# A change to a kernel

A Trainium2 kernel in raw Bass. Each change is traced through the code before it is run; then its result is given, and at the end why.

## The inputs

From the reference program:

~~~python
D_MODEL = 1024
BATCH = 1
SEQ = 256
DEPTH = 2
N_EVEN = (DEPTH + 1) // 2
N_ODD = DEPTH // 2
NORM_EPS = 1e-6
HEAD_DIM = 64
ROPE_DIM = HEAD_DIM // 4
ROPE_THETA = 500000.0
MASK_NEG = -1e30
RWKV_HEADS = 8
RWKV_WIDTH = RWKV_HEADS * HEAD_DIM
RWKV_DECAY_RANK = 32
RWKV_A_RANK = 32
RWKV_GATE_RANK = 96
RWKV_GN_EPS = 64e-5
RWKV_COLS = 3 * RWKV_WIDTH + RWKV_DECAY_RANK + RWKV_A_RANK + RWKV_GATE_RANK
RWKV_SPLITS = [RWKV_WIDTH, 2 * RWKV_WIDTH, 3 * RWKV_WIDTH, 3 * RWKV_WIDTH + RWKV_DECAY_RANK, 3 * RWKV_WIDTH + RWKV_DECAY_RANK + RWKV_A_RANK]
NSA_Q_HEADS = 8
NSA_KV_HEADS = 2
NSA_GROUP = NSA_Q_HEADS // NSA_KV_HEADS
NSA_WIDTH = NSA_Q_HEADS * HEAD_DIM
NSA_KV_WIDTH = NSA_KV_HEADS * HEAD_DIM
NSA_COLS = NSA_WIDTH + 6 * NSA_KV_WIDTH + 3 * NSA_Q_HEADS
NSA_SPLITS = [NSA_WIDTH + i * NSA_KV_WIDTH for i in range(7)]
CMP_BLOCK = 32
CMP_STRIDE = 16
CMP_HIDDEN = 2 * HEAD_DIM
SLC_BLOCK = 64
SLC_TOPN = 16
SLC_Q_CHUNK = 64
WINDOW = 512
WIN_BLOCK = 128
~~~

The reference program's inputs, by name, type and shape:

~~~text
x: float32 [1, 256, 1024]
norm_mix: float32 [2, 1024]
norm_ffn: float32 [2, 1024]
norm_final: float32 [1024]
hyb_w_in: float32 [1, 1024, 3000]
hyb_w_out: float32 [1, 1024, 1024]
rwkv_mu: float32 [1, 1696]
rwkv_w0: float32 [1, 512]
rwkv_w_up: float32 [1, 32, 512]
rwkv_a0: float32 [1, 512]
rwkv_a_up: float32 [1, 32, 512]
rwkv_g_up: float32 [1, 96, 512]
rwkv_k_k: float32 [1, 512]
rwkv_k_a: float32 [1, 512]
rwkv_r_k: float32 [1, 8, 64]
rwkv_gn_w: float32 [1, 512]
rwkv_gn_b: float32 [1, 512]
nsa_pe_k: float32 [1, 32, 64]
nsa_w1_k: float32 [1, 2048, 128]
nsa_b1_k: float32 [1, 128]
nsa_w2_k: float32 [1, 128, 64]
nsa_pe_v: float32 [1, 32, 64]
nsa_w1_v: float32 [1, 2048, 128]
nsa_b1_v: float32 [1, 128]
nsa_w2_v: float32 [1, 128, 64]
ssm_w_in: float32 [1, 1024, 5152]
ssm_conv_w: float32 [1, 4, 3072]
ssm_conv_b: float32 [1, 3072]
ssm_dt_bias: float32 [1, 32]
ssm_a_log: float32 [1, 32]
ssm_d: float32 [1, 32]
ssm_norm_w: float32 [1, 2048]
ssm_w_out: float32 [1, 2048, 1024]
moe_wg: float32 [2, 1024, 4]
moe_bg: float32 [2, 4]
moe_we: float32 [2, 1024, 32]
moe_be: float32 [2, 32]
moe_w_gate: float32 [2, 32, 1024, 512]
moe_w_up: float32 [2, 32, 1024, 512]
moe_w_down: float32 [2, 32, 512, 1024]
~~~

## The kernel

This version passes the check below. Parts that the changes do not touch are left out, as marked.

~~~python
import math
import numpy as np
import concourse.bass as bass
from concourse import mybir
from contextlib import ExitStack
F32 = mybir.dt.float32
F32R = mybir.dt.float32r
U32 = mybir.dt.uint32
I32 = mybir.dt.int32
ALU = mybir.AluOpType
ACT = mybir.ActivationFunctionType
AX = mybir.AxisListType
P = 128
D = 1024
SEQ = 256
HALVES = SEQ // P
KD = D // P
BANK = 512
NEG = -1e30
HEADS, HD = 8, 64
RW = HEADS * HD
W_RANK, A_RANK, G_RANK = 32, 32, 96
RWKV_COLS = 3 * RW + W_RANK + A_RANK + G_RANK
KV = 2
GQ = HEADS // KV
# ... lines 26 to 29 left out
NCMP, CBLK, CSTR = 15, 32, 16
# ... lines 31 to 33 left out
GROUPS = 4
# ... lines 35 to 39 left out
CAP, CAP_S = 64, 32
# ... lines 41 to 44 left out
FIXED = -(-NSLOT // CHUNKS)
BIG = 10
OVER = FIXED + 16
OVER_RING = 2
FIRST_KEY = 16384.0
def columns(spec):
    at, out = 0, {}
    for name, n in spec:
        out[name] = (at, n)
# ... lines 54 to 66 stand in the diff
                       ("ssm_d", DI // P), ("ssm_norm", DI // P),
                       ("rb0", 1), ("rb1", 1)])
ROWS, NROWS = columns([("mix0", D), ("ffn0", D), ("mix1", D), ("ffn1", D), ("final", D), ("gn_w", RW),
                       ("gn_b", RW), ("dt_bias", MH), ("a_log", MH)])
def shape_tables():
    c = np.zeros((P, NCONST), np.float32)
    def put(name, v):
        at, n = CONST[name]
        c[:, at:at + n] = v.reshape(P, n)
    i = np.arange(P)
    put("ident", np.eye(P))
    put("before", (i[:, None] < i[None, :]).astype(np.float32))
    put("upto", (i[:, None] <= i[None, :]).astype(np.float32))
    put("ones", np.ones((P, P)))
    head = np.arange(HEADS)
    put("headones", (i[:, None] // HD == np.arange(2)[None, :]).astype(np.float32))
    put("headsum", np.stack([head[None, :] == 2 * m + i[:, None] // HD for m in range(4)], 1).astype(np.float32))
    spread = np.zeros((P, 4, P), np.float32)
    for m in range(4):
        spread[:HEADS, m, :] = head[:, None] == 2 * m + i[None, :] // HD
    put("headspread", spread)
    loc, pos = i[:, None] % CHK, np.arange(CHK)
    put("ident64", (loc == pos[None, :]).astype(np.float32))
    put("strict_upto", np.concatenate([loc < pos[None, :], loc <= pos[None, :]], 1).astype(np.float32))
    put("slots", np.tile(np.arange(P) % CAP, (P, 1)))
    put("slots_s", np.tile(np.arange(P) % CAP_S, (P, 1)))
    e = np.arange(EXPERTS)
    put("key", np.tile(np.maximum(FIXED - e, 0) * FIRST_KEY - e, (P, 1)))
    put("scankeep", np.tile((np.arange(SEQ) % CHK != 0), (P, 1)))
    put("causal", np.concatenate([np.zeros((P, P)), np.where(i[None, :] <= i[:, None], 0, NEG)], 1))
    tok = i[:, None] + P * np.arange(HALVES)[None, :]
    end = np.arange(NCMP) * CSTR + CBLK - 1
    put("cmpok", (end[None, None, :] <= tok[:, :, None]).astype(np.float32))
    inv = np.power(np.float32(500000.0), -np.arange(ROPE_HALF, dtype=np.float32) * np.float32(2.0 / 16))
    ang = tok[:, :, None].astype(np.float32) * inv
    put("cos", np.cos(ang)), put("sin", np.sin(ang))
    cang = np.zeros((P, ROPE_HALF), np.float32)
    cang[:NCMP] = end[:, None].astype(np.float32) * inv
    put("ccos", np.cos(cang)), put("csin", np.sin(cang))
# ... lines 106 to 111 stand in the diff
    def __init__(self, key, new):
        self.key, self.n, self.new = key, 0, new
    def one(self, mark=None):
        self.n += 1
        if mark is not None:
            assert mark not in self.new, mark
            self.new[mark] = (self.key, self.n)
        return 1
def build(nc, a, known, new):
    ctx = ExitStack()
    sem = lambda name: ctx.enter_context(nc.semaphore(name))
    pe_done, act_done, dve_done, pool_done = sem("pe_done"), sem("act_done"), sem("dve_done"), sem("pool_done")
    sems = {"pe": pe_done, "act": act_done, "dve": dve_done, "pool": pool_done}
    E = {k: Count(k, new) for k in sems}
    PE, AC, DV, PO = E["pe"], E["act"], E["dve"], E["pool"]
    def at(*mark):
        who, n = known.get(mark, ("pe", 1))
        return sems[who], n
# ... lines 130 to 132 left out
    bank = [ctx.enter_context(nc.psum_tensor(f"bank{i}", [P, BANK], F32)) for i in range(4)]
# ... lines 134 to 137 left out
    def C(name, rows=P):
        o, n = CONST[name]
        return cst[0:rows, o:o + n] if o < SHARED else cst_hyb[0:rows, o - SHARED:o - SHARED + n]
    def FT(name, rows=P):
        o, n = FEAT[name]
        return feat[0:rows, o:o + n]
    def row_src(name):
        o, n = ROWS[name]
        return a["rows"][0:1, o:o + n].to_broadcast([P, n])
    turn = {"n": {}, "at": {}, "last": [None] * 8}
    def take(pe, *job, pool=tuple(range(8))):
        n = turn["n"].get(pool, 0)
        turn["n"][pool] = n + 1
        b = pool[n % len(pool)]
        if turn["last"][b] is not None:
            pe.wait_ge(*at("read", *turn["last"][b]))
        turn["last"][b] = job
        new[("bank",) + job] = ("pe", b)
        return bank[b]
    def bank_of(*job):
        return bank[known.get(("bank",) + job, ("pe", 0))[1]]
# ... lines 159 to 172 left out
    def norm_act(act, tag, junk, ss, std):
        from_sums = tag in ("mix1", "final")
        for t in (1, 0) if from_sums else (0, 1):
# ... lines 176 to 181 left out
            nc.scalar.activation(std[:, t:t + 1], ss[:, t:t + 1], ACT.Sqrt, scale=1.0 / D, bias=eps_n[:, 0:1]).then_inc(
                act_done, AC.one(("std", tag, t)))
    def norm_dve(dve, tag, std, rstd, hg, turns=True):
# ... lines 185 to 194 left out
        for t in range(HALVES):
# ... lines 196 to 200 left out
            if turns:
                nc.vector.tensor_scalar(diag[:, t, :], C("ident"), rstd[:, t:t + 1], None, ALU.mult).then_inc(
# ... lines 203 to 215 left out
    def turn_act(act, tag, dst, tiles):
        for t in range(HALVES):
            for q in range(tiles // 4):
                act.wait_ge(*at("turn", tag, t, q))
                nc.scalar.copy(dst[:, 4 * q:4 * q + 4, t * P:(t + 1) * P],
                               bank_of("turn", tag, t, q)[:, :].rearrange("p (k t) -> p k t", k=4)).then_inc(
                    act_done, AC.one(("read", "turn", tag, t, q)))
    s_ld = {n: sem("ld_" + n) for n in ("x", "small", "gain", "w0", "w1", "w2", "par", "nsaw", "wj", "out", "rw", "ident")}
# ... lines 224 to 248 left out
    ux = Area(AREA)("ux", [P, HALVES, KD, P])
# ... lines 250 to 253 left out
    hg_, uT_ = hg_("hg", [P, HALVES, D]), uT_("uT", [P, KD, SEQ])
# ... lines 255 to 272 left out
    wdt = Area(moe.at)("wdt", [P, KD, MH])
    sel = moe("sel", [P, HALVES, 2, CAP])
    gain = Area(moe.at + 4 * 2 * KD * CAP_S)("gain", [P, D])
    xg = moe("xg", [P, 2, KD, CAP])
    selw = moe("selw", [P, HALVES, 2, P])
    selT = moe("selT", [P, 2, SEQ])
    rw = Area(moe.at)("rw", [P, KD, LW])
# ... lines 280 to 303 left out
    def chunk_at(n):
        s, i = divmod(n, CHUNKS)
# ... lines 306 to 321 left out
    def main_piece(layer, s, c):
        n = unit_of(s, c)
        landed, count = LANDED[layer, n]
        return n % NSLOT, raw_main[landed], count
    hyb = Area(AREA)
    R4 = lambda name: hyb(name, [P, 4, SEQ])
    nsac = hyb("nsac", [P, HALVES, 4 * HD])
    zlo, lo3 = hyb("zlo", [P, 2, SEQ + 1]), hyb("lo3", [P, 2, SEQ])
# ... lines 330 to 336 stand in the diff
    par = hyb("par", [P, 4 * RW])
    hyb_fed = int((hyb.at - 2 * 4 * RW - AREA) // SLOT_BYTES)
    rn = hyb("rn", [HEADS, SEQ])
    rkw = hyb("rkw", [P, 4, 2])
    qT = hyb("qT", [P, 4, SEQ])
    kT = hyb("kT", [P, 2, KV, SEQ])
    cmpv = hyb("cmpv", [NCMP, KV, HD])
    kcT = hyb("kcT", [P, KV, NCMP])
    cpen = hyb("cpen", [P, HALVES, NCMP])
    pc = hyb("pc", [P, 2, HALVES, 4, NCMP])
# ... lines 347 to 362 left out
    zz = hyb("zz", [P, 12, SEQ])
    gate = hyb("gate", [P, HALVES, RW])
    uT = hyb("uT", [P, KD, SEQ])
    qk = hyb("qk", [P, HALVES, 2 * HEADS, HD])
    bon = hyb("bon", [P, HALVES, HEADS])
    st8 = hyb("st8", [P, HALVES, HEADS])
    hyb_half = hyb.slots()
    mixr = hyb("mixr", [P, HALVES, RW])
# ... lines 371 to 376 stand in the diff
    w1 = front[:, :].rearrange("p (l m) -> p l m", m=P)
    ar = front[:, 0:2 * D].rearrange("p (c x s) -> p c x s", c=4, x=2)
    vt = front[:, 2 * D:3 * D].rearrange("p (t d) -> p t d", t=HALVES)
    kt = front[:, 3 * D:4 * D].rearrange("p (t d) -> p t d", t=HALVES)
    pre = flat(uT[:, 0:4, :], "k", "t").rearrange("p (t d) -> p t d", t=HALVES)
    SL = HALVES * HEADS
    ring_ = flat(wr[:, :, :, :], "g", "k", "n")
    akr, xr_, wu = (ring_[:, 2 * D * i:2 * D * (i + 1)].rearrange("p (n x s) -> p n x s", n=SL, x=2) for i in range(3))
# ... lines 385 to 394 left out
    S = dd[:, :, :].rearrange("p j (c s) -> p j c s", c=4)
# ... lines 396 to 400 left out
    pcT = flat(mixr[0:NCMP, :, :], "t", "d").rearrange("p (n s) -> p n s", s=P)
# ... lines 402 to 412 left out
    UNITS = [(t, br, g) for t in range(HALVES) for br in range(2) for g in range(KV)]
# ... lines 414 to 417 left out
    at64 = lambda q: slice(CHK * q, CHK * q + CHK)
    head = lambda e, c: slice((2 * c + e) * HD, (2 * c + e + 1) * HD)
    chunk = lambda t, q: slice(t * P + CHK * q, t * P + CHK * (q + 1))
    tok = lambda t: slice(t * P, (t + 1) * P)
    with nc.Block(name="hyb", no_gpsimd_drain=True) as block:
        @block.sync
        def _(sp):
# ... lines 425 to 443 left out
            for x, n in enumerate("kv"):
                load(sp, "nsaw", w1[HD * x:HD * x + HD, :, :], a["nsa_w1_" + n][0].rearrange("(l d) m -> d l m", d=HD))
# ... lines 446 to 464 left out
        def _(dve):
# ... lines 466 to 471 left out
            def shifted(g, j):
# ... lines 473 to 476 left out
                for c in (c0, c0 + 1):
                    go(V.scalar_tensor_tensor(out=zz[:, c, :], in0=zz[:, c, :], scalar=FT("mu")[:, c:c + 1],
                                              in1=z[:, c, 1:SEQ + 1], op0=ALU.mult, op1=ALU.add), "zz", c)
            def shifted_lo(i, n, mu):
                dve.wait_ge(*at("read", "lo", i))
                did(V.tensor_tensor(lo3[0:n, i, :], zlo[0:n, i, 0:SEQ], zlo[0:n, i, 1:SEQ + 1], ALU.subtract))
                go(V.scalar_tensor_tensor(out=lo3[0:n, i, :], in0=lo3[0:n, i, :], scalar=FT(mu, n),
# ... lines 484 to 491 left out
            def scores(i):
# ... lines 493 to 496 left out
                mask = C("causal")[:, P:2 * P] if t == 0 else C("causal")
# ... lines 498 to 516 left out
            def compressed_turned(t):
                if t:
                    dve.wait_ge(*at("oc", 0))
                for e in range(2):
                    dve.wait_ge(*at("pcT", t, e))
                    go(V.tensor_copy(pcT[:, 4 * e:4 * e + 4, :],
                                     bank_of("pcT", t, e)[0:NCMP, :].rearrange("p (n s) -> p n s", n=4)),
                       "read", "pcT", t, e)
            nc.vector.memset(eps_n[:, 0:1], 1e-6)
            nc.vector.memset(eps_n[:, 1:2], GN_EPS)
# ... lines 527 to 532 stand in the diff
            norm_dve(dve, "mix0", std, rstd, u)
            dve.wait_ge(s_ld["small"], 48)
            ok = C("cmpok").rearrange("p (t n) -> p t n", t=HALVES)
            go(V.tensor_scalar(cpen[:, :, :], ok, 1.0, 1e30, ALU.subtract, ALU.mult))
            did(V.tensor_tensor(rkw[:, :, :], rep(C("headones"), 4), rep(FT("r_k"), 2, 2), ALU.mult), "rkw")
            dve.wait_ge(*at("read", "nsa", 1, 1))
            trig = [rep(C(n).rearrange("p (t d) -> p t d", t=HALVES), 2 * HEADS, 2) for n in ("cos", "sin")]
            rope(qk[:, :, :, :], *trig,
                 [rp[:, i].rearrange("p t (n d) -> p t n d", d=ROPE_HALF) for i in range(4)], "rope")
            dve.wait_ge(s_ld["nsaw"], 16 * 6)
            dve.wait_ge(*at("read", "cT"))
            for g in range(KV):
                for half in range(2):
                    go(V.tensor_tensor(blk[:, 16 * half:16 * half + 16, g * NCMP:(g + 1) * NCMP],
                                       cT[:, g, 16 * half:16 * half + 16 * NCMP].rearrange("d (n b) -> d b n", b=16),
                                       rep(pe_[:, 16 * half:16 * half + 16], NCMP, 2), ALU.add), "blk", g, half)
# ... lines 549 to 551 left out
            for x in range(2):
                dve.wait_ge(*at("hsg", x))
                go(V.tensor_tensor(hid[:, x, :], hid[:, x, :], hsg[:, x, :], ALU.mult), "hid", x)
            shifted(NK, 1)
            dve.wait_ge(dve_done, DV.n)
            go(V.tensor_tensor(kk[:, :, :], k4, rep(FT("k_k"), SEQ, 2), ALU.mult))
            dve.wait_ge(*at("cmp"))
            go(V.tensor_copy(cmpk[:, :, :, :], rep(bank_of("cmp")[0:NCMP, 0:2 * HD].rearrange(
                "p (g d) -> p g d", g=KV), 2, 2)))
            did(V.tensor_copy(cmpv[:, :, :], bank_of("cmp")[0:NCMP, 2 * HD:4 * HD].rearrange("p (g d) -> p g d", g=KV)),
                "read", "cmp")
            ctrig = [rep(C(n, NCMP), 2 * KV) for n in ("ccos", "csin")]
            rope(cmpk[:, :, :, :].rearrange("p g x d -> p (g x) d"), *ctrig,
                 [crp[:, i, :].rearrange("p (n d) -> p n d", d=ROPE_HALF) for i in range(4)], "crope")
            for c in range(4):
                dve.wait_ge(*at("dcy", c))
                go(V.tensor_tensor_scan(cum[:, c, :], C("scankeep"), dcy[:, c, :], 0.0, ALU.mult, ALU.add))
# ... lines 569 to 573 left out
            go(V.tensor_copy(kcT[:, :, :], bank_of("kcT")[:, 0:KV * NCMP].rearrange("p (g n) -> p g n", g=KV)),
# ... lines 575 to 577 left out
            did(V.scalar_tensor_tensor(out=kp[:, :, :], in0=amt[:, :, :], scalar=-1.0, in1=rep(FT("k_a"), SEQ, 2),
# ... lines 579 to 585 left out
            for e in range(2):
                dve.wait_ge(*at("sc", e))
                for t in range(HALVES):
                    go(V.scalar_tensor_tensor(out=pc[:, e, t], in0=bank_of("sc", e)[
                        :, 4 * NCMP * t:4 * NCMP * (t + 1)].rearrange("p (m c) -> p m c", m=4), scalar=SCALE,
# ... lines 591 to 594 left out
            go(V.tensor_tensor(pcs, pcs, rep(cmx[:, :], NCMP, 2), ALU.subtract), "cexp_in")
# ... lines 596 to 610 left out
            go(V.tensor_copy(scl[:, :, :], dd[:, :, :].rearrange("p c (j s) -> p c j s", s=CHK)[:, :, :, CHK - 1]),
# ... lines 612 to 621 left out
            did(V.tensor_tensor(pcs, pcs, rep(cmx[:, :], NCMP, 2), ALU.mult))
# ... lines 623 to 628 left out
            lev0, levT = C("lev0"), C("levT").rearrange("p (l s) -> p l s", s=CHK)
            pair = C("strict_upto").rearrange("p (x s) -> p x s", x=2)
            for e in range(2):
                dve.wait_ge(*at("nn", e))
                go(V.tensor_tensor(split(tri)[:, :, e],
                                   bank_of("nn", e)[:, :].rearrange("p (t c s) -> p t c s", t=HALVES, c=4),
                                   rep(rep(lev0, 4), HALVES), ALU.mult), "read", "nn", e)
            dve.wait_ge(dve_done, DV.n)
            go(V.tensor_tensor(tri, tri, rep(C("ident64"), SL), ALU.add), "tri0")
# ... lines 638 to 646 left out
            go(V.tensor_tensor(lv[:, 1], nrb[:, :, 0, :], rep(levT[:, 1], SL), ALU.mult), "lvl", 1)
            did(V.tensor_tensor(triT, nrb[:, :, 0, :], rep(levT[:, 0], SL), ALU.mult))
            go(V.tensor_tensor(triT, triT, rep(C("ident64"), SL), ALU.add), "triT0")
# ... lines 650 to 656 left out
            def masked(l):
                if l > 1:
                    dve.wait_ge(*at("prod", l - 1, 1))
                go(V.tensor_tensor(lv[:, (l + 1) % 2], nrb[:, :, 0, :], rep(levT[:, l + 1], SL), ALU.mult),
                   "lvl", l + 1)
            def grown(l):
                for g in range(2):
                    for name, dst in (("dT", tri), ("dTT", triT)):
# ... lines 665 to 668 left out
                        go(V.tensor_tensor(sl, bank_of(name, l, g)[:, :].rearrange("p (c s) -> p c s", s=CHK), sl,
# ... lines 670 to 712 left out
            new[("read", "g", 0)] = new[("S", 1)]
            def maps(j):
                dve.wait_ge(*at("qm", j))
                both = bank_of("qm", j)[:, :].rearrange("p (c x s) -> p c x s", c=4, x=2)
                if j < NCHK - 1:
                    go(V.tensor_tensor(mt[:, j - 1], both[:, :, 1, :], rep(C("ident64"), 4), ALU.add), "mt", j)
                go(V.tensor_tensor(qt[:, j], both[:, :, 0, :], ar[:, :, 1, CHK * j:CHK * (j + 1)], ALU.add), "qt", j)
                new[("read", "qm", j)] = ("dve", DV.n)
# ... lines 721 to 725 left out
                did(V.tensor_tensor(S[:, j + 1], gs[:, j - 1], rep(scl[:, :, j], HD, 2), ALU.mult), "S", j + 1)
# ... lines 727 to 733 left out
            for t in range(HALVES):
                rows = slice(0, P) if t else slice(CHK, P)
                dve.wait_ge(*at("read", "y", t))
                for e in range(2):
                    dve.wait_ge(*at("qs", t, e))
                    go(V.tensor_tensor(byhead(mixr[rows, t, :])[:, e], byhead(mixr[rows, t, :])[:, e],
                                       bank_of("qs", t, e)[rows, 0:256].rearrange("p (c i) -> p c i", c=4),
# ... lines 741 to 759 left out
        def _(act):
# ... lines 761 to 764 left out
            A.copy(junk[:, 0:1], h[:, 0, 0:1]).then_inc(act_done, AC.one())
            new[("h", "mix0", 0)] = new[("h", "mix0", 1)] = ("act", AC.n)
            norm_act(act, "mix0", junk, ss, std)
            turn_act(act, "mix0", uT, KD)
            def columns_read(g, j):
                act.wait_ge(*at("feat", g, j))
                A.copy(z[:, 4 * g + 2 * j:4 * g + 2 * j + 2, 1:SEQ + 1],
                       bank_of("feat", g, j)[:, :].rearrange("p (c t) -> p c t", c=2)).then_inc(
                    act_done, AC.one(("read", "feat", g, j)))
            def exps(i):
                t, br, g = UNITS[i]
                act.wait_ge(*at("nmx", i))
                for n in range(GQ):
                    s = pr[:, i % 2, n, 0:P * (t + 1)]
                    A.activation(s, s, ACT.Exp, bias=nmx[:, i, n:n + 1], accum_out=den[:, i, n:n + 1]).then_inc(
                        act_done, AC.one())
                new[("exp", i)] = ("act", AC.n)
            def weights_read(i):
                for q in range(UNITS[i][0] + 1):
# ... lines 784 to 786 left out
                    A.copy(pT[:, i % 2, 4 * q:4 * q + 4, :], bank_of("ptT", i, q)[:, :].rearrange(
                        "p (n s) -> p n s", n=4)).then_inc(act_done, AC.one(("read", "ptT", i, q)))
            for t in range(HALVES):
                act.wait_ge(*at("nsa", 0, t))
                A.copy(qk[:, t, 0:HEADS, :], bank_of("nsa", 0, t)[:, :].rearrange("p (n d) -> p n d", d=HD)).then_inc(
                    act_done, AC.one(("read", "nsa", 0, t)))
            for t in range(HALVES):
                act.wait_ge(*at("nsa", 1, t))
                b = bank_of("nsa", 1, t)
                A.copy(qk[:, t, HEADS:2 * HEADS, :].rearrange("p (n x) d -> p n x d", x=2),
                       rep(b[:, 0:4 * HD].rearrange("p (n d) -> p n d", d=HD), 2, 2)).then_inc(act_done, AC.one())
                A.copy(nsac[:, t, :], b[:, 4 * HD:8 * HD]).then_inc(act_done, AC.one(("read", "nsa", 1, t)))
            for t in range(HALVES):
                act.wait_ge(*at("nsa", 2, t))
                A.copy(nsav[:, t, :], bank_of("nsa", 2, t)[:, 0:VG]).then_inc(act_done, AC.one(("read", "nsa", 2, t)))
            act.wait_ge(*at("cT"))
            A.copy(cT[:, :, :], bank_of("cT")[:, :].rearrange("p (g t) -> p g t", g=KV)).then_inc(
                act_done, AC.one(("read", "cT")))
            for i, (c0, n) in enumerate(LO):
                act.wait_ge(*at("lo", i))
                A.copy(zlo[0:n, i, 1:SEQ + 1], bank_of("lo", i)[0:n, 0:SEQ]).then_inc(
                    act_done, AC.one(("read", "lo", i)))
            for j in range(2):
                act.wait_ge(*at("qT", j))
                A.copy(qT[:, 2 * j:2 * j + 2, :], bank_of("qT", j)[:, :].rearrange("p (n t) -> p n t", n=2)).then_inc(
                    act_done, AC.one(("read", "qT", j)))
            for br in range(2):
                act.wait_ge(*at("kT", br))
                A.copy(kT[:, br, :, :], bank_of("kT", br)[:, :].rearrange("p (n t) -> p n t", n=2)).then_inc(
                    act_done, AC.one(("read", "kT", br)))
            act.wait_ge(*at("zlo", 0))
            A.activation(lo3[0:W_RANK, 0, :], lo3[0:W_RANK, 0, :], ACT.Tanh).then_inc(act_done, AC.one(("tanh",)))
            act.wait_ge(*at("zlo", 1))
            A.activation(lo3[0:G_RANK, 1, :], lo3[0:G_RANK, 1, :], ACT.Sigmoid).then_inc(act_done,
                                                                                      AC.one(("sgate",)))
# ... lines 822 to 834 stand in the diff
                i = A.activation(kk2[:, c, :], k4[:, c, :], ACT.Square, scale=FT("k_k")[:, c:c + 1])
            i.then_inc(act_done, AC.one(("kk2",)))
            for name, dst, bias in (("wup", dcy, "w0"), ("aup", amt, "a0")):
                for j in range(2):
                    act.wait_ge(*at(name, j))
                    for c in (2 * j, 2 * j + 1):
                        A.activation(dst[:, c, :], bank_of(name, j)[:, (c % 2) * SEQ:(c % 2 + 1) * SEQ], ACT.Sigmoid,
                                     bias=FT(bias)[:, c:c + 1]).then_inc(
                            act_done, AC.one(("dcy" if dst is dcy else "amt", c)))
                    new[("read", name, j)] = ("act", AC.n)
# ... lines 845 to 853 left out
            for t in range(HALVES):
                act.wait_ge(*at("gup", t))
                A.copy(gate[:, t, :], bank_of("gup", t)[:, :]).then_inc(act_done, AC.one(("read", "gup", t)))
# ... lines 857 to 863 left out
            def attention_read(t):
                act.wait_ge(*at("attended", 2 * t + 1))
                A.copy(srcn[:, :, tok(t)].rearrange("p (m e) t -> p e m t", e=2),
# ... lines 867 to 869 left out
            def by_slot(name, dst, t):
                act.wait_ge(*at(name, t))
                A.copy(dst[:, slot(t, 0, 0):slot(t, 2, 0), :].rearrange("p (e c) s -> p e c s", e=2),
                       byslot(bank_of(name, t))).then_inc(act_done, AC.one(("read", name, t)))
            def by_token(name, dst, t):
                act.wait_ge(*at(name, t))
                A.copy(dst[:, t, :], bank_of(name, t)[:, :]).then_inc(act_done, AC.one(("read", name, t)))
            def products_read(l):
                for g in range(2):
# ... lines 879 to 881 left out
                    A.copy(prod[:, HEADS * g:HEADS * g + HEADS, :],
                           bank_of("prod", l, g)[:, :].rearrange("p (c s) -> p c s", s=CHK)).then_inc(
                        act_done, AC.one(("read", "prod", l, g)))
            act.wait_ge(*at("bon"))
            A.copy(bon[:, :, :], bank_of("bon")[:, 0:2 * HEADS].rearrange("p (t n) -> p t n", t=2)).then_inc(
# ... lines 887 to 905 left out
            for t in range(HALVES):
                act.wait_ge(*at("akv", t))
                A.copy(xr_[:, slot(t, 0, 0):slot(t, 2, 0), 1, :],
# ... lines 909 to 918 left out
            for t in range(HALVES):
                act.wait_ge(*at("wu", t, 0))
                A.copy(wu[:, slot(t, 0, 0):slot(t, 0, 4), :, :],
# ... lines 922 to 924 left out
            for j in range(1, NCHK - 1):
                act.wait_ge(*at("g", j))
                A.copy(gs[:, j - 1], bank_of("g", j)[:, 0:256].rearrange("p (c i) -> p c i", c=4)).then_inc(
# ... lines 928 to 932 left out
            for t in range(HALVES):
                act.wait_ge(*at("gnsum", t))
                A.activation(st8[:, t, :], st8[:, t, :], ACT.Sqrt, scale=1.0 / HD, bias=eps_n[:, 1:2]).then_inc(
                    act_done, AC.one(("gnsqrt", t)))
            for t in range(HALVES):
                act.wait_ge(*at("turnr", t))
                A.copy(srcr[:, :, tok(t)], bank_of("turnr", t)[:, :].rearrange("p (k t) -> p k t", k=4)).then_inc(
                    act_done, AC.one(("read", "turnr", t)))
        @block.tensor
        def _(pe):
            T = nc.tensor
            left, right = (0, 1, 2, 3), (4, 5, 6, 7)
            inner, held = (0, 1, 2), (3,)
            ident = C("ident")
# ... lines 947 to 949 left out
            def by_tokens(g, n):
                w = weights(g)
                for t in range(HALVES):
                    b = take(pe, "nsa", g, t, pool=left)
                    for k in range(KD):
                        i = T.matmul(b[:, 0:n], uT[:, k, tok(t)], w[:, k, 0:n], start=(k == 0), stop=(k == KD - 1))
                    i.then_inc(pe_done, PE.one(("nsa", g, t)))
            def by_channels(g, kind, j):
                w = weights(g)
                b = take(pe, "feat", kind, j, pool=left)
                for c in range(2):
                    for k in range(KD):
                        i = T.matmul(b[:, c * SEQ:(c + 1) * SEQ], w[:, k, (2 * j + c) * P:(2 * j + c + 1) * P],
                                     uT[:, k, :], start=(k == 0), stop=(k == KD - 1))
                i.then_inc(pe_done, PE.one(("feat", kind, j)))
                if j:
                    new[("group", g)] = ("pe", PE.n)
# ... lines 967 to 971 left out
            turn_pe(pe, "mix0", u, KD)
# ... lines 973 to 976 left out
            new[("group", 0)] = ("pe", PE.n)
            by_tokens(1, 512)
            new[("group", 1)] = ("pe", PE.n)
            by_tokens(2, VG)
            pe.wait_ge(*at("read", "nsa", 1, 1))
            turned(("cT",), [nsac[:, t, tok(g)] for g in range(KV) for t in range(HALVES)], left)
            for x, (o, m) in enumerate(LO):
                b = take(pe, "lo", x, pool=left)
                for k in range(KD):
                    i = T.matmul(b[0:m, 0:SEQ], wr[:, 0, k, o:o + m], uT[:, k, :], start=(k == 0), stop=(k == KD - 1))
                i.then_inc(pe_done, PE.one(("lo", x)))
            new[("group", 2)] = ("pe", PE.n)
            pe.wait_ge(*at("rope"))
            two = lambda t, n: flat(qk[:, t, n:n + 2, :], "n", "d")
            for j in range(2):
                turned(("qT", j), [two(t, 4 * j + 2 * m) for m in range(2) for t in range(HALVES)], left)
            for br in range(2):
# ... lines 994 to 1012 stand in the diff
            pe.wait_ge(*at("tanh"))
            for x, name in enumerate(("wup", "aup")):
                lo = slice(W_RANK * x, W_RANK * (x + 1))
                for j in range(2):
                    b = take(pe, name, j, pool=right)
                    for c in (2 * j, 2 * j + 1):
                        i = T.matmul(b[:, (c % 2) * SEQ:(c % 2 + 1) * SEQ], par[lo, c * P:(c + 1) * P], lo3[lo, 0, :],
                                     start=True, stop=True)
                    i.then_inc(pe_done, PE.one((name, j)))
            pe.wait_ge(*at("hid", 1))
            b = take(pe, "cmp", pool=left)
            for x in range(2):
                for g in range(KV):
                    i = T.matmul(b[0:NCMP, (2 * x + g) * HD:(2 * x + g + 1) * HD],
                                 hid[:, x, g * NCMP:(g + 1) * NCMP], w2[:, x, :], start=True, stop=True)
# ... lines 1028 to 1030 left out
            for c in range(4):
                i = T.matmul(b[0:HEADS, 0:SEQ], C("headsum")[:, HEADS * c:HEADS * c + HEADS], kk2[:, c, :],
# ... lines 1033 to 1035 left out
            b = take(pe, "kcT", pool=left)
            for g in range(KV):
                i = T.transpose(b[:, g * NCMP:(g + 1) * NCMP], flat(cmpk[:, g, :, :], "x", "d"),
                                ident[0:NCMP, 0:NCMP])
            i.then_inc(pe_done, PE.one(("kcT",)))
            by_channels(4, NR, 0)
            def scores(i):
                t, br, g = UNITS[i]
                w = P * (t + 1)
                bs = [take(pe, "s", i, e, pool=left if i < 2 else inner) for e in range(2)]
                for m in range(2):
                    for e in range(2):
                        o = T.matmul(bs[e][:, m * w:(m + 1) * w], qT[at64(e), 2 * g + m, tok(t)],
# ... lines 1049 to 1051 left out
            def weights_turned(i):
                pe.wait_ge(*at("weighted", i))
                for q in range(UNITS[i][0] + 1):
                    turned(("ptT", i, q), [pr[:, i % 2, n, tok(q)] for n in range(GQ)], inner if i else left)
            out = {}
            def attended(pair):
                t, br, _ = UNITS[2 * pair]
                for g in range(KV):
# ... lines 1060 to 1062 left out
                for q in range(t + 1):
                    for g in range(KV):
                        v0 = br * KV * HD + g * HD
# ... lines 1066 to 1069 left out
            def compressed_turned(t):
                for e in range(2):
                    pe.wait_ge(*at("pc", e))
                    b = take(pe, "pcT", t, e, pool=inner)
                    for m in range(4):
                        i = T.transpose(b[0:NCMP, m * P:(m + 1) * P], pc[:, e, t, m, :], ident)
                    i.then_inc(pe_done, PE.one(("pcT", t, e)))
            def compressed_out(t):
                pe.wait_ge(*at("read", "pcT", t, 1))
                weights = pcT.rearrange("p (e m) s -> p e m s", e=2)
                for g in range(KV):
# ... lines 1081 to 1086 left out
            bs = [take(pe, "sc", e, pool=left) for e in range(2)]
            for t in range(HALVES):
                for m in range(4):
                    for e in range(2):
                        i = T.matmul(bs[e][:, (4 * t + m) * NCMP:(4 * t + m + 1) * NCMP], qT[at64(e), m, tok(t)],
# ... lines 1092 to 1101 left out
            for j in range(2):
                b = take(pe, "rnb", j, pool=right)
                for c in (2 * j, 2 * j + 1):
                    i = T.matmul(b[:, (c % 2) * SEQ:(c % 2 + 1) * SEQ], C("headspread", HEADS)[:, c * P:(c + 1) * P],
# ... lines 1106 to 1109 left out
            def against(name, left_):
                for t in range(HALVES):
                    bs = [take(pe, name, t, e, pool=right) for e in range(2)]
                    for c in range(4):
                        for e in range(2):
                            for q in range(2):
                                i = T.matmul(bs[e][at64(q), 2 * c * CHK:2 * (c + 1) * CHK].rearrange(
# ... lines 1117 to 1121 left out
            bs = [take(pe, "nn", e, pool=right) for e in range(2)]
            for t in range(HALVES):
                for c in range(4):
                    for e in range(2):
                        for q in range(2):
                            i = T.matmul(bs[e][at64(q), (t * 4 + c) * CHK:(t * 4 + c + 1) * CHK],
# ... lines 1128 to 1147 left out
            def squares(b, g, left_, right_):
                for s in range(HEADS):
                    for q in range(2):
                        i = T.matmul(b[at64(q), s * CHK:(s + 1) * CHK], left_[at64(q), HEADS * g + s, :],
# ... lines 1152 to 1217 left out
            for t in range(HALVES):
                pe.wait_ge(*at("read", "dTT", LAST, t))
                for e in range(2):
                    b = take(pe, "wu", t, e, pool=right)
                    for c in range(4):
                        for q in range(2):
                            i = T.matmul(b[at64(q), 2 * c * CHK:2 * (c + 1) * CHK], triT[at64(q), slot(t, e, c), :],
# ... lines 1225 to 1236 left out
            def queries(j):
                t, q = j // 2, j % 2
                b = take(pe, "qm", j, pool=right)
                for c in range(4):
                    for e in range(2):
                        i = T.matmul(b[at64(e), 2 * c * CHK:2 * (c + 1) * CHK], wu[at64(q), slot(t, e, c), 0, :],
# ... lines 1243 to 1255 left out
            def carried(j, bs, last):
                q = j % 2
                for c in range(4):
                    for e in range(2):
                        i = T.matmul(bs[e][at64(q), c * HD:(c + 1) * HD], qt[at64(e), j, c, :], S[at64(e), j, c, :],
# ... lines 1261 to 1263 left out
            def step(j):
# ... lines 1265 to 1286 left out
            step(1)
# ... lines 1288 to 1290 left out
            step(2)
# ... lines 1292 to 1297 left out
            js = [[take(pe, "join", "hyb", t, c, pool=left) for c in range(2)] for t in range(HALVES)]
# ... lines 1299 to 1332 left out
    def experts(layer, then):
        tag = f"ffn{layer}"
        new[("h", tag, 0)] = new[("h", tag, 1)] = ("dve", DV.n)
        ids = C("slots")[:, 0:EXPERTS]
# ... lines 1337 to 1341 left out
        def router_act(act):
# ... lines 1343 to 1345 left out
            turn_act(act, tag, uT_, KD)
            act.wait_ge(*at("logits", tag))
            S.activation(lgT[:, :], bank_of("logits", tag)[:, 0:SEQ], ACT.Identity, bias=FT(f"rb{layer}")).then_inc(
                act_done, AC.one(("read", "logits", tag)))
            act.wait_ge(*at("de", tag))
            for t in range(HALVES):
                S.activation(gex[:, t, :], bank_of("folded", tag)[:, t * LG:t * LG + EG], ACT.Exp, bias=ngm[:, t:t + 1],
# ... lines 1353 to 1355 left out
        def router_pe(pe):
            T = nc.tensor
            for t in range(HALVES):
                pe.wait_ge(*at("h", tag, t))
                for n in range(2):
                    i = T.matmul(bank[ACC[2 * t + n]][:, :], C("ident"), h[:, t, n * BANK:(n + 1) * BANK], start=True,
                                 stop=False)
            i.then_inc(pe_done, PE.one(("opened", tag)))
            turn_pe(pe, tag, hg_, KD, pool=FREE)
# ... lines 1365 to 1367 left out
            for k in range(KD):
                lo = LW * (k % 2)
                i = T.matmul(b[lo:lo + LW, 0:SEQ], rw[:, k, :], uT_[:, k, :], start=(k < 2), stop=(k >= KD - 2))
            i.then_inc(pe_done, PE.one(("logits", tag)))
            pe.wait_ge(*at("read", "logits", tag))
            b = take(pe, "folded", tag, pool=(TURN_BANK,))
            for t in range(HALVES):
                i = T.matmul(b[:, t * LG:(t + 1) * LG], lgT[:, t * P:(t + 1) * P], C("ident64")[:, 0:LG], start=True,
                             stop=True)
            i.then_inc(pe_done, PE.one(("folded", tag)))
            for j in range(3):
                T.matmul(bank[GU_BANK][:, :], C("ident"), cst[:, 0:BANK], start=True, stop=True)
            pe.wait_ge(*at("hit", tag))
            b = take(pe, "rank", tag, pool=(SIDE_BANK,))
            T.matmul(b[:, 0:HALVES * EXPERTS], C("before"), hit[:, :, :], start=True, stop=False)
            T.matmul(b[:, EXPERTS:2 * EXPERTS], C("ones"), hit[:, 0, :], start=False, stop=True).then_inc(
                pe_done, PE.one(("rank", tag)))
            b = take(pe, "count", tag, pool=(Y_BANK,))
            for t in range(HALVES):
                i = T.matmul(b[:, 0:EXPERTS], C("ones"), hit[:, t, :], start=(t == 0), stop=(t == HALVES - 1))
            i.then_inc(pe_done, PE.one(("count", tag)))
        def router_dve(dve):
# ... lines 1390 to 1397 left out
            for t in range(HALVES):
                go(V.tensor_scalar(ux[:, t], hg_[:, t, :].rearrange("p (q k) -> p k q", k=KD), rstd_[:, t:t + 1], None,
                                   ALU.mult), "uhi", tag, t)
            dve.wait_ge(*at("folded", tag))
            lg = bank_of("folded", tag)[:, 0:HALVES * LG].rearrange("p (t c) -> p t c", t=HALVES)
# ... lines 1403 to 1445 left out
        def counts_dve(dve):
# ... lines 1447 to 1452 left out
            did(V.scalar_tensor_tensor(out=key[:, 0, :], in0=counted, scalar=float(EXPERTS), in1=C("key"), op0=ALU.mult,
                                       op1=ALU.add))
            did(V.tensor_copy(count[:, :], counted))
        xg_s = flat(xg[:, :, :, :], "x", "k", "s")[:, 0:2 * KD * CAP_S].rearrange("p (x k s) -> p x k s", x=2, k=KD)
# ... lines 1457 to 1496 left out
        def act_pass(act, ps, b0, p0, plan, opens=False):
# ... lines 1498 to 1517 left out
            def run(t):
                small, next_small, first, last = pair_of(plan, t)
                n, to = (CAP_S, sg_s) if small else (CAP, sg[:, :, :])
                for odd in range(2):
                    e = t * 2 + odd
                    act.wait_ge(S["used"], USES * (b0 + e) + 2)
                    nc.scalar.copy(gus[:, :, :], bank[GU_BANK][:, :].rearrange("p (q j) -> p j q", j=4)).then_inc(
# ... lines 1525 to 1891 left out
    with nc.Block(name="ssm", no_gpsimd_drain=True) as block:
# ... lines 1893 to 2015 left out
                go(V.tensor_copy(h[:, t, :], sums[:, t, :]), "read", "sums", t)
# ... lines 2017 to 2099 left out
        def _(act):
# ... lines 2101 to 2108 left out
            def conv_silu(h):
                G, j = XJ[h]
                for c in (4 * G + 2 * j, 4 * G + 2 * j + 1):
                    act.wait_ge(*at("conv", c))
                    A.activation(xc(c), xc(c), ACT.Silu, bias=FT("conv_b")[:, c:c + 1]).then_inc(
                        act_done, AC.one(("xc", c)))
            def tokens_read(g):
                for t in range(HALVES):
# ... lines 2117 to 2119 left out
                    A.copy(xt[:, g % 2, t, :], bank_of("xt", g, t)[:, :]).then_inc(
# ... lines 2121 to 2134 left out
            def root(g):
# ... lines 2136 to 2138 left out
                A.activation(rs[:, :], bank_of("sum", g)[:, 0:SEQ], ACT.Sqrt, scale=1.0 / BANK,
                             bias=eps_n[:, 2:3]).then_inc(act_done, AC.one(("ysqrt", g)))
# ... lines 2141 to 2148 left out
            A.activation(dtv[:, :, :], dtv[:, :, :], ACT.Ln, bias=1.0).then_inc(act_done, AC.one(("ln1p",)))
# ... lines 2150 to 2211 left out
        def _(pe):
# ... lines 2213 to 2247 left out
            def total(g):
                parts = 1 if g < GROUPS - 1 else 4
                pe.wait_ge(*at("added" if parts == 1 else "square", g))
# ... lines 2251 to 2278 left out
            T.matmul(b[:, MH:2 * MH], C("upto"), ad[:, 1, :], start=False, stop=True).then_inc(
# ... lines 2280 to 2372 left out
def kernel(**inputs):
# ... lines 2374 to 2378 left out
    rows = _np.zeros((1, NROWS), _np.float32)
# ... lines 2380 to 2403 left out
    part = lambda at, n: _np.arange(RWKV_COLS + at, RWKV_COLS + at + n)
# ... lines 2405 to 2416 left out
        at, _ = FEAT[f"rb{i}"]
# ... lines 2418 to 2420 left out
    for last in (False, True):
# ... lines 2422 to 2425 left out
        new = {}
# ... lines 2427 to 2430 left out
~~~

## The check

Each version is built for the chip and then run in the instruction-level simulator with its race detector on. The run must end, and the outputs must be finite and agree with the reference within bounds. A version can fail by a data race, a semaphore race, a deadlock, NaN or inf, wrong values, a read of memory that it has not written, or a refusal by the build. The simulator fills memory that was never written with NaN and refuses most reads of bytes that still belong to an earlier tile.

## Change 1, to the kernel above

~~~diff
--- before.py
+++ after.py
@@ -54,13 +54,14 @@
         at += n
     return out, at
 CHK = 64
+BLK = 32
 NCHK = SEQ // CHK
 LEVELS = range(1, 6)
 CONST, NCONST = columns([("ident", 128), ("before", 128), ("upto", 128), ("ones", 128),
                          ("ident64", CHK), ("slots", 128), ("slots_s", 128), ("key", 32),
                          ("headones", 2), ("headsum", 32), ("headspread", 512), ("scankeep", 256), ("strict_upto", 2 * CHK),
                          ("causal", 256), ("cmpok", 30), ("cos", 16), ("sin", 16), ("ccos", 8), ("csin", 8),
-                         ("lev0", CHK), ("levT", 6 * CHK)])
+                         ("lev0", CHK), ("levT", 6 * CHK), ("fold", BLK)])
 SHARED = CONST["headones"][0]
 FEAT, NFEAT = columns([("mu", 12), ("mu_wa", 1), ("mu_g", 1), ("w0", 4), ("a0", 4), ("k_k", 4),
                        ("k_a", 4), ("r_k", 4), ("b1_k", 1), ("b1_v", 1), ("conv_w", 4 * NXT), ("conv_b", NXT),
@@ -106,6 +107,7 @@
     lev = np.stack([(loc >> (l + 1) == pos[None, :] >> (l + 1)) & (loc >> l & 1 == 1)
                     & (pos[None, :] >> l & 1 == 0) for l in range(6)], 1).astype(np.float32)
     put("lev0", lev[:, 0])
+    put("fold", (i[:, None] % BLK == np.arange(BLK)[None, :]).astype(np.float32))
     put("levT", np.tile(lev[:CHK].transpose(2, 1, 0), (2, 1, 1)))
     return c
 class Count:
@@ -330,7 +332,7 @@
     cT = hyb("cT", [P, KV, SEQ])
     w2 = hyb("w2", [P, 2, HD])
     pe_ = hyb("pe_", [P, CBLK])
-    blk = hyb("blk", [P, CBLK, KV * NCMP])
+    blk = hyb("blk", [P, CBLK, BLK])
     hid, hsg = hyb("hid", [P, 2, KV * NCMP]), hyb("hsg", [P, 2, KV * NCMP])
     cmpk = hyb("cmpk", [NCMP, KV, 2, HD])
     crp = hyb("crp", [NCMP, 4, 2 * KV * ROPE_HALF])
@@ -371,6 +373,7 @@
     amt, dcy = R4("amt"), R4("dcy")
     wr = hyb("wr", [P, 2, KD, BANK])
     cst_hyb = hyb("cst_hyb", [P, NCONST - SHARED])
+    hid4 = hyb("hid4", [P, 2, P])
     flat = lambda ap, *dims: ap.rearrange("p " + " ".join(dims) + " -> p (" + " ".join(dims) + ")")
     u = front[:, 0:2 * D].rearrange("p (t d) -> p t d", t=HALVES)
     junk = front[:, 3 * D:4 * D]
@@ -527,6 +530,7 @@
             nc.vector.memset(eps_n[:, 2:3], 1e-5)
             nc.vector.memset(eps_n[:, 3:4], 0.0)
             nc.vector.memset(z[:, :, 0:1], 0.0)
+            nc.vector.memset(blk[:, :, KV * NCMP:BLK], 0.0)
             nc.vector.memset(zlo[:, :, 0:1], 0.0).then_inc(dve_done, DV.one(("consts",)))
             dve.wait_ge(s_ld["ident"], 16)
             dve.wait_ge(s_ld["x"], 16)
@@ -822,13 +826,17 @@
             A.activation(gts[:, :, :], nsav[:, :, 4 * HD:4 * HD + 24], ACT.Sigmoid).then_inc(act_done,
                                                                                           AC.one(("gates",)))
             columns_read(NK, 0)
+            act.wait_ge(*at("hid", "parts"))
+            for x in range(2):
+                A.copy(hid4[:, x, :], bank_of("hid", "part", x)[:, 0:P]).then_inc(
+                    act_done, AC.one(("read", "hid", "part", x)))
+            act.wait_ge(*at("hid", "mm"))
             for x, n in enumerate("kv"):
-                act.wait_ge(*at("hid", "mm", x))
-                A.activation(hsg[:, x, :], bank_of("hid", "mm", x)[:, 0:KV * NCMP], ACT.Sigmoid,
-                             bias=FT("b1_" + n)).then_inc(act_done, AC.one())
-                A.activation(hid[:, x, :], bank_of("hid", "mm", x)[:, 0:KV * NCMP], ACT.Identity,
-                             bias=FT("b1_" + n)).then_inc(act_done, AC.one(("hsg", x)))
-                new[("read", "hid", "mm", x)] = ("act", AC.n)
+                folded = bank_of("hid", "mm")[:, BLK * x:BLK * x + KV * NCMP]
+                A.activation(hsg[:, x, :], folded, ACT.Sigmoid, bias=FT("b1_" + n)).then_inc(act_done, AC.one())
+                A.activation(hid[:, x, :], folded, ACT.Identity, bias=FT("b1_" + n)).then_inc(
+                    act_done, AC.one(("hsg", x)))
+            new[("read", "hid", "mm")] = ("act", AC.n)
             columns_read(NK, 1)
             act.wait_ge(*at("zz", 7))
             for c in range(4):
@@ -994,19 +1002,25 @@
                 turned(("kT", br), [two(t, HEADS + 4 * br + 2 * g) for g in range(KV) for t in range(HALVES)], left)
             by_channels(3, NK, 0)
             pe.wait_ge(*at("blk", 1, 1))
-            bs = [take(pe, "hid", "mm", x, pool=left) for x in range(2)]
+            bs = [take(pe, "hid", "part", x, pool=left) for x in range(2)]
+            for l in range(CBLK):
+                q = slice(BLK * (l % 4), BLK * (l % 4) + BLK)
+                for x in range(2):
+                    rows = slice(HD * x, HD * x + HD)
+                    i = T.matmul(bs[x][q, 0:P], blk[rows, l, :], w1[rows, l, :], start=(l < 4), stop=(l >= CBLK - 4))
+            i.then_inc(pe_done, PE.one(("hid", "parts")))
             w = weights(3)
             b = take(pe, "feat", NK, 1, pool=left)
-            for l in range(CBLK):
-                for x in range(2):
-                    i = T.matmul(bs[x][:, 0:KV * NCMP], w1[HD * x:HD * x + HD, l, :], blk[HD * x:HD * x + HD, l, :],
-                                 start=(l == 0), stop=(l == CBLK - 1))
-                    if l == CBLK - 1:
-                        i.then_inc(pe_done, PE.one(("hid", "mm", x)))
-                if l % 2:
-                    c, step = divmod(l // 2, KD)
-                    i = T.matmul(b[:, c * SEQ:(c + 1) * SEQ], w[:, step, (2 + c) * P:(3 + c) * P], uT[:, step, :],
-                                 start=(step == 0), stop=(step == KD - 1))
+            for c in range(2):
+                for k in range(KD):
+                    i = T.matmul(b[:, c * SEQ:(c + 1) * SEQ], w[:, k, (2 + c) * P:(3 + c) * P], uT[:, k, :],
+                                 start=(k == 0), stop=(k == KD - 1))
+                if c == 0:
+                    pe.wait_ge(*at("read", "hid", "part", 1))
+                    f = take(pe, "hid", "mm", pool=left)
+                    for x in range(2):
+                        i = T.matmul(f[:, BLK * x:BLK * x + BLK], hid4[:, x, :], C("fold"), start=True, stop=True)
+                    i.then_inc(pe_done, PE.one(("hid", "mm")))
             i.then_inc(pe_done, PE.one(("feat", NK, 1)))
             new[("group", 3)] = ("pe", PE.n)
             pe.wait_ge(*got("par"))
~~~

### Trace

1. Hunks in order.
 - Constants: `BLK = 32`, and `("fold", BLK)` appended to `CONST`, so NCONST and `cst_hyb` grow by 32 columns.
 - `shape_tables`: `put("fold", ...)`, shape 128x32.
 - `blk`: from [P, 32, 30] to [P, 32, 32]; later `hyb` addresses move, and `hyb_fed` is computed after it.
 - `hid4`: new [P, 2, 128], last in the printed `hyb` list.
 - Vector: memset of `blk[:, :, 30:32]`.
 - Scalar: two copies from banks ("hid","part",x) into `hid4`, then activations from a single bank ("hid","mm").
 - Tensor: 64 matmuls into two part banks, a plain feat NK 1 group, and a fold of two matmuls placed between its halves. Pool `left` has one more take.

2. Algebra. Before, each bank held sum over l of w1[rows,l,:].T @ blk[rows,l,:], [128, 30]. Now `T.matmul(bs[x][q, 0:P], blk[rows, l, :], w1[rows, l, :], ...)` has K=64, M=32, N=128, and gives the transpose, [32 blocks, 128 channels], in quadrant l % 4.
 - Trip l=0: q = 0:32, start. l=3: q = 96:128, start. l=14: q = 64:96, neither flag. l=28 to 31: stop in each quadrant.
 - Each quadrant sums eight values of l. `fold[p, j]` is 1 where p % 32 == j. Thus hid4[:, x, :].T @ fold is [128 channels, 32 blocks], the sum of four quadrants. Columns 0 to 29 equal the old result, up to fp32 ordering.

3. Do the four starts in one bank erase one another? The Trainium skill (PSUM) says a first matmul clears bits over the bank times the quadrants that it writes. M=32 starting at 32q is one quadrant, so start at l=1 leaves quadrant 0's bits alone. Partitions in a quadrant are all active, since M is exactly 32; this is why `blk` is padded from 30. The groups are independent.

4. Can two row tiles meet in a bank? x=0 uses rows 0:64 and writes bs[0]; x=1 uses rows 64:128 and writes bs[1]. Two successive `take` calls in a four-bank pool give different banks. Within one bank only column tiles differ, on disjoint partitions. No collision of row tiles.

5. Operand legality. Output starts 0, 32, 64, 96 and row starts 0, 64 are the tile positions the Trainium skill (TensorE) lists, and N=128 floats is 512 bytes of a 2 KiB bank. Column tiling from `hyb` operands already occurs: `b[at64(q), ...]` with `triT` as weights. The default element type of `hyb` is left out, but `blk` and `triT` are created or viewed by the same allocator. The fold has K=128, M=128, N=32, full array.

6. Are the pad columns written before the first read? `nc.vector.memset(blk[:, :, KV * NCMP:BLK], 0.0)` covers 30:32 for all 32 l and all 128 partitions. The loop over g and half writes columns 0:15 and 15:30 for l 0:16 and 16:32. So all 32 columns are defined. The memset has no increment, but a later memset on the in-order Vector queue carries ("consts",), and ("blk",1,1) increments much later on the same queue. `pe.wait_ge(*at("blk", 1, 1))` thus covers the pad, with many Vector instructions between. Vector's adds write disjoint columns from the memset.

7. Does anything else own `blk`'s bytes at that early memset? `blk` is a fresh allocation in the printed `hyb` sequence, whereas `u` and `junk` lie in `front`. A load that reuses the slots would come after `blk` is consumed; its wait is left out. Nothing printed conflicts.

8. `fold` data. C("fold") falls in `cst_hyb`, as its offset exceeds SHARED. Vector waits `s_ld["small"], 48` before reading `cmpok` from the same tensor, and that precedes "blk". The tensor engine waits ("blk",1,1), so the load is ordered before the fold. The load's own slice is left out; `cst_hyb` is sized from NCONST.

9. Part evacuation. `i.then_inc(pe_done, PE.one(("hid", "parts")))` is on the last matmul, l=31, x=1. Matmuls complete in program order, so both banks are final. Scalar copies [:, 0:128] of all 128 partitions, written by four quadrants, and marks each copy. `pe.wait_ge(*at("read", "hid", "part", 1))` is the later Scalar count; Scalar is strict FIFO, so it includes part 0. `hid4` is full before the fold reads it.

10. Bank turns in `left`. From the printed order: qT0, qT1, kT0, kT1, feat NK 0, part 0, part 1, feat NK 1, mm. With qT0 at bank a: NK 0 = a, part 0 = a+1, part 1 = a+2, NK 1 = a+3, mm = a again.
 - part 0 waits the read of qT1, part 1 that of kT0, NK 1 that of kT1; Scalar performs these before `columns_read(NK, 0)`.
 - mm waits ("read","feat",NK,0), done before Scalar waits for the parts. mm and NK 1 are in different banks, so mm's starts do not clear NK 1's bits.

11. Is there a cycle? Scalar: NK 0 read, wait parts, two copies, wait mm, activations, then NK 1 read. Tensor: parts, half of NK 1, wait copies, fold, other half, NK 1 increment. Scalar never waits for NK 1 before the copies. Vector waits ("hsg", x), then shifted(NK, 1). No cycle.

12. Two folds share bank mm: columns 0:32 and 32:64, each single-matmul with start. The second clears bits but not the first's data. The increment is on x=1 after both. Scalar reads 0:30 and 32:62. `new[("read", "hid", "mm")]` is set after both reads and serves the next take of that bank.

13. Marks. Removed names are ("hid","mm",x) and ("read","hid","mm",x). `known.get(mark, ("pe", 1))` would silently weaken a leftover user. The printed lines have none; `take` now uses the new job names. ("hid",0/1) from Vector and ("hsg",x) persist, and no new name repeats. `w1` reuse through `ar`, `vt`, `kt` can rest on ("hsg", x): hsg follows mm, which follows all part matmuls. Those writes are partly left out.

14. Rotation by one. Old sequence had three takes here, now four, so later `left` jobs shift a bank, including what `held` (3,) inherits. cmp takes part 0's bank and kcT part 1's, both already read; NR 0 takes NK 1's bank, which Scalar reads without needing later tensor work. Banks are found through `bank_of`, so readers follow. Later uses are partly left out.

15. Space: 32*2*4 = 256, plus 1024, plus 128 bytes: 1408 bytes per partition. The total cannot be formed. `hyb_fed` is computed from the moved address, so it follows.

16. Weighing. No fault followed from the printed lines. The riskiest new access is the fold's read of `hid4` between the two halves of NK 1, closed by `pe.wait_ge(*at("read", "hid", "part", 1))` with `mm` in NK 0's read bank. The remaining doubt lies in hidden users of the removed marks, the area limit and the rotated banks. The forecast is a pass.

Verdict before the run: it passes the check (chance of passing: 74 in 100).

### Result

The version passed the check. It also gave the right result on a Trainium2 chip.

## Why change 1 passed

A near version failed with a data race:

~~~text
PsumBankConflict: PSUM bank conflict (core 0): Activation READ(bank1) and the earlier PE WRITE(bank1) both use PSUM bank 5, partitions 0-31, and nothing orders them: the earlier instruction is PE instruction #190 and engine Activation is only synchronized with PE instructions through #189.
Prior Instruction I-1123 :  PE Matmult out=[dt.float32@bank1_set+32:[[512, 128], [1, 32]]] in=[dt.float32@cst_hyb_145_set+1712:[[1744, 128], [1, 32]], dt.float32@hid4_146_set+128:[[256, 128], [1, 128]]] start_tensor_calc=True stop_tensor_calc=True tile_size=(128, 128) tile_position=(0, 0)  update:S[pe_done]++1
[cut]
~~~

From that version to this one:

~~~diff
--- before.py
+++ after.py
@@ -831,6 +831,6 @@
                 A.copy(hid4[:, x, :], bank_of("hid", "part", x)[:, 0:P]).then_inc(
                     act_done, AC.one(("read", "hid", "part", x)))
+            act.wait_ge(*at("hid", "mm"))
             for x, n in enumerate("kv"):
-                act.wait_ge(*at("hid", "mm", x))
                 folded = bank_of("hid", "mm")[:, BLK * x:BLK * x + KV * NCMP]
                 A.activation(hsg[:, x, :], folded, ACT.Sigmoid, bias=FT("b1_" + n)).then_inc(act_done, AC.one())
@@ -1020,6 +1020,6 @@
                     f = take(pe, "hid", "mm", pool=left)
                     for x in range(2):
-                        T.matmul(f[:, BLK * x:BLK * x + BLK], hid4[:, x, :], C("fold"), start=True,
-                                 stop=True).then_inc(pe_done, PE.one(("hid", "mm", x)))
+                        i = T.matmul(f[:, BLK * x:BLK * x + BLK], hid4[:, x, :], C("fold"), start=True, stop=True)
+                    i.then_inc(pe_done, PE.one(("hid", "mm")))
             i.then_inc(pe_done, PE.one(("feat", NK, 1)))
             new[("group", 3)] = ("pe", PE.n)
~~~

The place most easily broken is the fold bank. Two matmuls, for x=0 and x=1, write columns 0:32 and 32:64 of one PSUM bank on all 128 partitions, and Scalar reads that bank in four activations, two for each x. Disjoint columns give no protection: the Trainium skill (PSUM) states that two engines on one bank and quadrant at once collide, whichever columns they touch.

What keeps it right is one increment after the second matmul, `i.then_inc(pe_done, PE.one(("hid", "mm")))`, and `act.wait_ge(*at("hid", "mm"))` before the first activation. Matmuls complete in program order, so both writes are done before Scalar reads.

The near version marked each matmul `("hid", "mm", x)` and waited for `x` inside Scalar's loop. Scalar could then read x=0's columns while x=1's matmul was writing. The message shows this: the PE write is `bank1_set+32` with `hid4_146_set+128`, which is x=1; it is PE instruction #190, and Activation is synchronized only through #189, likely x=0's increment. The deciding rule, bank and partitions rather than address, is in both the message and the skill page.

The message prints the PE instruction only; that the reader is the x=0 activation is likely.

The trace in hindsight. The forecast was right. Step 12 decided it: "The increment is on x=1 after both", with Scalar reading afterwards. It named the shared bank and the single increment, but gave the clearing of bits as the concern and did not say that a read of x=0's columns during x=1's write would collide. Step 16 ranked the `hid4` read as riskiest instead of the fold bank.

The 1408 bytes recount: 256 + 1024 + 128. Steps 5, 7, 8, 13, 14 and 15 rested partly on left-out lines; the pass settles those doubts for the simulator, and the reported chip run gave the right result.

To carry over. When a change packs two matmul results into one PSUM bank, check that the reader waits for the last matmul into that bank and quadrant, even when it reads only the first result's columns.
